# A change to a kernel

A Trainium2 kernel in raw Bass. Each change is traced through the code before it is run; then its result is given, and at the end why.

## The inputs

From the reference program:

~~~python
D_MODEL = 1024
BATCH = 1
SEQ = 256
DEPTH = 2
DEC_BATCH = 8
DEC_SEQ = 1
PAST_LEN = 2048
PAGE_SIZE = 128
D_INNER = D_MODEL
SSM_HEAD_DIM = 64
SSM_HEADS = D_INNER // SSM_HEAD_DIM
SSM_GROUPS = 2
SSM_HPG = SSM_HEADS // SSM_GROUPS
D_STATE = 128
CONV_WIDTH = 4
CONV_DIM = D_INNER + 2 * SSM_GROUPS * D_STATE
SSD_CHUNK = 128
MLA_HEADS = 8
QK_NOPE = 64
QK_ROPE = 32
V_HEAD = 64
Q_LORA = 384
KV_LORA = 256
ROPE_THETA = 10000.0
Q_BLOCK = 128
ATTN_SCALE = (QK_NOPE + QK_ROPE) ** -0.5
PEER_HEADS = 8
N_KEYS = 128
N_EXPERTS = N_KEYS * N_KEYS
PEER_D_KEY = 256
PEER_TOPK = 16
PEER_BLOCK = 128
EPS = 1e-6
_SIZES = (D_MODEL, D_MODEL, D_INNER, CONV_DIM, SSM_HEADS, Q_LORA, KV_LORA, QK_ROPE)
IN_DIM = sum(_SIZES)
SPLIT_POINTS = tuple(int(s) for s in np.cumsum(_SIZES)[:-1])
kernel_name = "hybrid_ssd_mla_peer_step"
~~~

The reference program's inputs, by name, type and shape:

~~~text
x_prompt: float32 [1, 256, 1024]
x_sample: float32 [8, 1, 1024]
cache_latent: float32 [2, 160, 128, 256]
cache_krope: float32 [2, 160, 128, 32]
state_ssm: float32 [2, 8, 2, 8, 64, 128]
state_conv: float32 [2, 8, 3, 1536]
page_table: int32 [8, 16]
norm_mix: float32 [2, 1024]
w_in: float32 [2, 1024, 5296]
b_gate: float32 [2, 2048]
conv_w: float32 [2, 4, 1536]
conv_b: float32 [2, 1536]
dt_bias: float32 [2, 16]
a_log: float32 [2, 16]
d_skip: float32 [2, 16]
ssm_norm: float32 [2, 1024]
w_ssm_proj: float32 [2, 1024, 1024]
q_norm: float32 [2, 384]
w_qb: float32 [2, 384, 768]
kv_norm: float32 [2, 256]
w_kvb: float32 [2, 256, 1024]
w_mla_proj: float32 [2, 512, 1024]
w_out: float32 [2, 1024, 1024]
norm_ffn: float32 [2, 1024]
peer_wq: float32 [2, 1024, 2048]
peer_keys: float32 [2, 8, 2, 128, 128]
peer_u: float32 [2, 16384, 1024]
peer_v: float32 [2, 16384, 1024]
norm_final: float32 [1024]
~~~

## The kernel

This version passes the check below. Parts that the changes do not touch are left out, as marked.

~~~python
from contextlib import ExitStack
from itertools import chain
import numpy as np
import concourse.bass as bass
from concourse import mybir
ALU = mybir.AluOpType
ACT = mybir.ActivationFunctionType
AX = mybir.AxisListType
F32 = mybir.dt.float32
I32 = mybir.dt.int32
U32 = mybir.dt.uint32
D_MODEL, SEQ, DEPTH, SAMPLES = 1024, 256, 2, 8
TOKENS = SEQ + SAMPLES
HEADS, GROUPS, HEAD_DIM, D_STATE, CONV = 16, 2, 64, 128, 4
CONV_DIM = D_MODEL + 2 * GROUPS * D_STATE
A_HEADS, NOPE, ROPE, V_HEAD, Q_LORA, KV_LORA = 8, 64, 32, 64, 384, 256
PAST, PAGE = 2048, 128
PAGES = PAST // PAGE
SCALE = (NOPE + ROPE) ** -0.5
P_HEADS, N_KEYS, TOPK = 8, 128, 16
N_EXPERTS = N_KEYS * N_KEYS
EPS = 1e-6
NEG = -1e30
P = 128
TILES = [(0, P), (P, P), (SEQ, SAMPLES)]
DC = D_MODEL // P
C_DT = 3 * D_MODEL + CONV_DIM
IN_DIM = C_DT + HEADS + Q_LORA + KV_LORA + ROPE
BLOCK = 256
MAIN_BLOCKS = C_DT // BLOCK
TAIL = [(0, 272), (272, 256), (528, 160)]
TAIL_W = IN_DIM - C_DT
T_CQ, T_CKV, T_KR = HEADS, HEADS + Q_LORA, HEADS + Q_LORA + KV_LORA
PAD = CONV - 1
CONV_ROW = PAD + SEQ + CONV * SAMPLES
CONV_OUT = CONV_ROW - PAD
S_COL = PAD + SEQ
CC = CONV_DIM // P
PIECE = PAST // P
PIECES = PAGE // PIECE
RING = 8
PE_SLOTS, VECTOR_SLOTS = (0, 1, 2, 4, 5, 6), (3, 7)
REST = 4
TURNS = (P // RING, P // RING, TOPK // RING)
BEFORE = [sum(TURNS[:t]) for t in range(4)]
U_DONE = [RING * (n + 1) for n in BEFORE]
U_USES = [2 * n for n in BEFORE]
V_USES = [2 * BEFORE[t] + TURNS[t] for t in range(3)] + [2 * BEFORE[3]]
PE_USES = [len(PE_SLOTS) * n for n in BEFORE]
VECTOR_USES = [len(VECTOR_SLOTS) * n for n in BEFORE]
VEC_ROWS = CONV * CC + CC + 2 * DC
CONSTS = {}
# ... lines 53 to 79 left out
CONST_ARRAY = constants()
class Ring:
    def __init__(self, eng, full, free, banks):
        self.eng, self.full, self.free, self.banks = eng, full, free, banks
        self.n, self.base = 0, 0
    def fill(self, ahead=0):
        self.eng.wait_ge(self.free, self.base + self.n + ahead + 1)
        return self.banks[(self.n + ahead) % 4]
    def filled(self, ins):
        ins.then_inc(self.full, 1)
        self.n += 1
    def all_emptied(self):
        self.eng.wait_ge(self.free, self.base + self.n + 4)
    def read(self, ahead=0):
        self.eng.wait_ge(self.full, self.base + self.n + ahead + 1)
        return self.banks[(self.n + ahead) % 4]
    def emptied(self, ins, wait=False, banks=1):
        ins.then_inc(self.free, banks)
        self.n += banks
        if wait:
            self.eng.wait_ge(self.free, self.base + self.n + 4)
    def enter(self, i, per):
        self.base = i * per
        self.per = per
    def leave(self, turns):
        self.base = 0
        self.n += (turns - 1) * self.per
class Own:
    def __init__(self, eng, sem):
        self.eng, self.sem, self.n, self.base = eng, sem, 0, 0
    def then(self, ins):
        ins.then_inc(self.sem, 1)
        self.n += 1
        self.eng.wait_ge(self.sem, self.base + self.n)
    def enter(self, i, per):
        self.base, self.per, self.at = i * per, per, self.n
    def leave(self, turns):
        assert self.n - self.at == self.per, (self.n - self.at, self.per)
        self.base = 0
        self.n += (turns - 1) * self.per
def cut(names, offset=0):
    out = {}
    for name, size in names:
        out[name] = (offset, offset + size)
        offset += size
    return out, offset
ARENA_SSD, A1 = cut([
    ("vrows", 128), ("cstate", CONV_DIM), ("z", DC * TOKENS), ("pad", CC * CONV_ROW), ("conv", CC * CONV_ROW),
    ("sig", CC * CONV_ROW), ("xt", 3 * D_MODEL), ("bt", 2 * 256), ("bcs", 512), ("xdt", 2 * D_MODEL), ("cb", 512),
    ("hpt", 1024), ("y", 3 * D_MODEL),
])
ARENA_SSD["el"] = (ARENA_SSD["sig"][0], ARENA_SSD["sig"][0] + 2048)
# ... lines 132 to 136 left out
s0 = ARENA_SSD["sig"][0]
ARENA_SSD["st"] = (s0, s0 + 2048)
ARENA_SSD["stx"] = ARENA_SSD["xdf"]
ARENA_SSD["stc"] = ARENA_SSD["xde"]
ARENA_SSD["rawt"] = (ARENA_SSD["xdt"][0], ARENA_SSD["xdt"][0] + CONV_DIM)
ARENA_ATT, A2 = cut([
    ("wkt", 2048), ("ck", 2 * 4096), ("cr", 2 * 512), ("kt", 4096 + 512), ("qpt", A_HEADS * TOKENS),
# ... lines 144 to 159 left out
ARENA_PEER, A3 = cut([
    ("ring", RING * D_MODEL), ("keys", 2048), ("keyst", 2048), ("sc", 2048), ("qz", 2 * 576),
    ("cand", 2048), ("hot", 2048), ("top", 256), ("topi", 256), ("topf", 256), ("ctop", 128), ("ctopi", 128),
    ("idx", 3 * P), ("wgt", 3 * P), ("dots", P), ("hr", D_MODEL), ("acc", D_MODEL), ("diag", RING * P), ("zero", P), ("dot8", RING),
    ("s0", 256), ("sel1", 128), ("sel2", 128), ("stage", 16), ("i1", 128), ("settled", 2 * RING + 1),
])
def build(nc, layers, a, out):
    (o_yp, o_ys, o_latp, o_krp, o_ssmp, o_convp, o_lats, o_krs, o_ssms, o_convs) = out
    with ExitStack() as ctx:
        def sb(name, cols, dt=F32):
            return ctx.enter_context(nc.sbuf_tensor(name, [P, cols], dt))
        sems = {}
        def sem(name):
            if name not in sems:
                sems[name] = ctx.enter_context(nc.semaphore(name))
            return sems[name]
        def bc(ap, axis, n):
            u = ap.unsqueeze(axis)
            shape = list(u.shape)
            shape[axis] = n
            return u.to_broadcast(shape)
        def of_layer(name, l):
            ap = a[name]
            rest = "bcdef"[: len(ap.shape) - 1]
            s = ap[bass.ds(l, 1)] if len(ap.shape) == 1 else ap[(bass.ds(l, 1),) + (slice(None),) * len(rest)]
            return s.rearrange(f"a {' '.join(rest)} -> (a {rest[0]}) {' '.join(rest[1:])}")
# ... lines 186 to 189 left out
        sin = cst("sin").rearrange("p (t k) -> p t k", t=3)
        x = sb("x", 3 * D_MODEL)[:, :].rearrange("p (t d) -> p t d", t=3)
        hbuf = sb("h", 3 * D_MODEL)
        h = hbuf[:, :].rearrange("p (t d) -> p t d", t=3)
        shared = sb("ht_tok", 2 * A_HEADS * TOKENS)
# ... lines 195 to 203 left out
        cqt = sb("cqt", 3 * TOKENS)[:, :].rearrange("p (c t) -> p c t", c=3)
        nrow = sb("nrow", D_MODEL)
        kvn = sb("kvn", KV_LORA)
        qn = sb("qn", 3)
        ssmn = sb("ssmn", DC)
        vt = sb("vt", VEC_ROWS)
        hd = sb("hd", 3 * HEADS)
        st = sb("st", 64)
        dtb = sb("dtb", 8 * 48)
        acs = sb("acs", 64)
# ... lines 214 to 224 left out
        ps = ctx.enter_context(nc.psum_tensor("ps", [P, 8, 512], F32))
        def place(table):
            return lambda name: arena[:, table[name][0]:table[name][1]]
        ssd, mla, peer = place(ARENA_SSD), place(ARENA_ATT), place(ARENA_PEER)
        zt = ssd("z").rearrange("p (c t) -> p c t", c=DC)
        yt = zt
        pad = ssd("pad").rearrange("p (c t) -> p c t", c=CC)
        conv = ssd("conv").rearrange("p (c t) -> p c t", c=CC)
        sig = ssd("sig").rearrange("p (c t) -> p c t", c=CC)
        zsig = ssd("sig")[:, 0:DC * TOKENS].rearrange("p (c t) -> p c t", c=DC)
        xt = ssd("xt").rearrange("p (t d) -> p t d", t=3)
        bt = ssd("bt").rearrange("p (t n) -> p t n", t=2)
        bcs = ssd("bcs")
        xdt = ssd("xdt").rearrange("p (t d) -> p t d", t=2)
        cb = ssd("cb").rearrange("p (k l) -> p k l", k=4)
        hpt = ssd("hpt").rearrange("p (g q) -> p g q", g=2)
        y = ssd("y").rearrange("p (t d) -> p t d", t=3)
        el = ssd("el").rearrange("p (h l) -> p h l", h=HEADS)
        xde = ssd("xde")
        hs = ssd("hs")
        xdf = ssd("xdf").rearrange("p (t d) -> p t d", t=2)
        stt = ssd("st").rearrange("p (s c n) -> p s c n", s=2, c=DC)
        stx = ssd("stx").rearrange("p (s c n) -> p s c n", s=2, c=DC)
        stc = ssd("stc")
        rawt = ssd("rawt")
        wkv = mla("wkv").rearrange("p (c n) -> p c n", c=2)
        wkt = mla("wkt").rearrange("p (h r) -> p h r", h=A_HEADS)
        ck = mla("ck").rearrange("p (s j r) -> p s j r", s=2, j=PIECE)
        cr = mla("cr").rearrange("p (s j r) -> p s j r", s=2, j=PIECE)
        kt = mla("kt")[:, 0:4096].rearrange("p (c j t) -> p c j t", c=2, j=PIECE)
        krt = mla("kt")[:, 4096:4608].rearrange("p (q t) -> p q t", q=4)
        qpt = mla("qpt").rearrange("p (h t) -> p h t", h=A_HEADS)
        ql = mla("ql").rearrange("p (c h t) -> p c h t", c=2, h=A_HEADS)
        qpad = mla("qpad").rearrange("p (b q h) -> p b q h", b=SAMPLES, q=4)
        qnt = mla("qnt").rearrange("p (h t) -> p h t", h=A_HEADS)
        wqb = mla("wqb").rearrange("p (c n) -> p c n", c=3)
        sc = mla("s").rearrange("p (h t) -> p h t", h=A_HEADS)
        pt = mla("pt").rearrange("p (k h t) -> p k h t", k=2, h=A_HEADS)
        ot = mla("ot").rearrange("p (c t) -> p c t", c=4)
# ... lines 264 to 276 left out
        ea, dec, decf, nacs, tmp16, eend = (ex[:, 32 * k:32 * k + 32].rearrange("p (t h) -> p t h", t=2) for k in range(6))
        exs4 = exs[:, :].rearrange("p (c k b) -> p c k b", c=DC, k=2)
        dtx3 = dtx[:, :].rearrange("p (c b) -> p c b", c=DC)
        ysm3 = ysm[:, :].rearrange("p (c b) -> p c b", c=DC)
        ss, rt, rs = st[:, 0:3], st[:, 3:6], st[:, 6:9]
        ss6, rt6, rs6 = st[:, 9:15], st[:, 15:21], st[:, 21:27]
        wblock = lambda s, chunks, cols: wring[:, s * DC * 272:s * DC * 272 + chunks * cols].rearrange(
            "p (c n) -> p c n", c=chunks)
# ... lines 285 to 292 left out
        i1 = peer("i1").bitcast(U32)
        sel1, sel2, dots, hr, acc, zero, dot8 = (peer(n) for n in ("sel1", "sel2", "dots", "hr", "acc", "zero", "dot8"))
        idx = peer("idx").bitcast(I32).rearrange("p (t k) -> p t k", t=3)
        wgt = peer("wgt").rearrange("p (t k) -> p t k", t=3)
# ... lines 297 to 299 left out
        def turns_of(eng, t):
            if t < 2:
                with eng.Fori(0, TURNS[t]) as i:
                    yield i
            else:
                yield from range(TURNS[t])
        def pairs_of_turns(eng, t):
            if t < 2:
                with eng.Fori(0, TURNS[t] // 2) as i:
                    yield i
            else:
                yield from range(TURNS[t] // 2)
# ... lines 312 to 315 left out
        def of_layer_out(ap, l):
            rest = "bcdef"[: len(ap.shape) - 1]
            return ap[(bass.ds(l, 1),) + (slice(None),) * len(rest)].rearrange(f"a {' '.join(rest)} -> (a {rest[0]}) {' '.join(rest[1:])}")
        def span(used):
            numbers = [s.num for s in used.values()]
            assert len(numbers) == max(numbers) - min(numbers) + 1
            return range(min(numbers), max(numbers) + 1)
        with nc.Block() as block:
            @block.sync
            def _(sp):
                sp.dma_start(consts[:, :], a["consts"]).then_inc(sem("first_loads"), 16)
                sp.dma_start(x[:, 0:2, :], a["x_prompt"].rearrange("o (t p) d -> p (o t) d", p=P)).then_inc(sem("first_loads"), 16)
                sp.wait_ge(sem("x_zeroed"), 1)
                sp.dma_start(x[0:SAMPLES, 2, :], a["x_sample"].rearrange("b o d -> (b o) d")).then_inc(sem("first_loads"), 16)
                with nc.allow_non_contiguous_dma(reason="page numbers, once"):
                    for b in range(SAMPLES):
                        sp.dma_start(page_idx[:, b:b + 1], bc(a["page_table"][b, :], 1, PIECES).rearrange(
                            "g (r o) -> g r o", o=1)).then_inc(sem("first_loads"), 16)
                sp.wait_ge(sem("first_loads"), 16 * (3 + SAMPLES))
            @block.vector
            def _(dve):
                dve.memset(x[:, 2, :], 0.0).then_inc(sem("x_zeroed"), 1)
                dve.memset(layer_off[:, :], 0.0).then_inc(sem("off_zeroed"), 1)
                dve.wait_ge(sem("first_loads"), 16 * (3 + SAMPLES))
                dve.tensor_copy(pagef[:, 0:SAMPLES], page_idx[:, 0:SAMPLES]).then_inc(sem("pagef"), 1)
                dve.wait_ge(sem("pagef"), 1)
                dve.tensor_scalar(pagef[:, SAMPLES:], pagef[:, 0:SAMPLES], float(PIECES), cst("piece"),
                                  ALU.mult, ALU.add).then_inc(sem("pagef"), 1)
                dve.wait_ge(sem("pagef"), 2)
        nc.all_engine_barrier(sems_to_clear=span(sems))
        with nc.Fori(0, layers) as layer:
            with nc.Block() as block:
                @block.tensor
                def _(pe):
# ... lines 350 to 353 left out
                    def next_block(chunks, cols, base=None):
                        n = state["n"]
                        pe.wait_ge(sem(f"block{n % 2}_loads"), (0 if base is None else base) + 16 * (n // 2 + 1))
                        state["n"] += 1
                        state["fresh"] = True
                        return wblock(n % 2, chunks, cols)
                    def product(dst, w, rhs, chunks, start=True, stop=True):
                        for c in range(chunks):
                            last = pe.matmul(dst, w(c), rhs(c), start=start and c == 0, stop=stop and c == chunks - 1)
                            if state["fresh"]:
                                last.then_inc(sem("blocks_begun"), 1)
                                state["fresh"] = False
                        return last
                    def turn(dst, src, rows):
                        return pe.transpose(dst, src, ident[0:rows, 0:rows])
                    def turn_narrow(dst, src, rows):
                        return pe.matmul(dst, src, ident[0:rows, 0:rows], start=True, stop=True)
                    def feature_major(src, chunks=DC):
                        for c in range(chunks):
                            b = aux.fill()
                            for t, (t0, rows) in enumerate(TILES):
                                last = turn(ps[:, b, t0:t0 + rows], src(t)[0:rows, :].rearrange("p (q c) -> p c q", c=chunks)[:, c, :], rows)
                            aux.filled(last)
                    pe.wait_ge(sem("vec_loads"), 48)
                    b = aux.fill()
                    aux.filled(turn(ps[:, b, 0:VEC_ROWS], ssd("vrows")[0:VEC_ROWS, :], VEC_ROWS))
                    pe.wait_ge(sem("h_ready"), 1)
                    feature_major(lambda t: h[:, t, :])
# ... lines 382 to 395 left out
                    for c in range(CC):
                        last = turn(ps[:, b, c * 24:c * 24 + 24], ssd("cstate")[0:24, c * P:(c + 1) * P], 24)
                    aux.filled(last)
                    for first, cols in TAIL:
# ... lines 400 to 461 left out
                    for t in range(2):
# ... lines 463 to 470 left out
                        for g in range(GROUPS):
                            pe.wait_ge(sem("mix_ready"), 2 * t + g + 1)
                            b = aux.fill()
                            for e in range(8):
                                hh = 8 * g + e
                                last = pe.matmul(ps[:, b, e * 64:(e + 1) * 64], el[:, hh, :], xdt[:, t, hh * 64:(hh + 1) * 64], start=True, stop=True)
                            aux.filled(last)
                            if t == 1:
# ... lines 479 to 603 left out
                        def some(n):
                            for _ in range(n):
                                next(rest, None)
# ... lines 607 to 715 left out
                    for t in range(3):
# ... lines 717 to 731 left out
                        for half in range(2):
                            aux.filled(pe.matmul(ps[0:outs, banks[half], :], close[0:rows, 0:outs], acc[0:rows, half * 512:(half + 1) * 512],
                                                 start=False, stop=True, skip_group_check=True))
                @block.vector
                def _(dve):
# ... lines 737 to 742 left out
                    def copy_out(dst, cols, rows=P):
                        b = aux.read()
                        aux.emptied(dve.tensor_copy(dst, ps[0:rows, b, 0:cols]))
                    def copy4(dst, rows=P):
                        copy_out(dst, 512, rows)
                    def rstd(total, mean, root, inverse, width, square_sem, root_sem):
                        dve.wait_ge(sem(square_sem), 1)
                        dve.tensor_scalar(mean, total, 1.0 / width, EPS, ALU.mult, ALU.add).then_inc(sem(square_sem + "_mean"), 1)
                        dve.wait_ge(sem(root_sem), 1)
                        then(dve.reciprocal(inverse, root))
# ... lines 753 to 757 left out
                    dve.nop().then_inc(sem("vt_ready"), 1)
                    rstd(ss, ss, rt, rs, D_MODEL, "x_squares", "x_root")
                    dve.wait_ge(sem("nrow_load"), 16)
                    for t in range(3):
# ... lines 762 to 828 left out
                    for t in range(2):
                        then(dve.tensor_tensor(heads(xdt[:, t, :]), heads(xt[:, t, :]), bc(dt[:, t, :], 2, 64), ALU.mult))
                    dve.wait_ge(sem("decays_ready"), 1)
                    dve.tensor_tensor(heads(xde), heads(xdt[:, 0, :]), bc(dec[:, 0, :], 2, 64), ALU.mult).then_inc(sem("xde_ready"), 1)
                    for t in range(2):
                        last = dve.tensor_tensor(heads(xdf[:, t, :]), heads(xdt[:, t, :]), bc(decf[:, t, :], 2, 64), ALU.mult)
                    last.then_inc(sem("xdf_ready"), 1)
                    for g in range(GROUPS):
# ... lines 837 to 850 left out
                            aux.emptied(dve.tensor_tensor(yg, yg, ps[:, b, :], ALU.add), wait=True)
                            if t == 1:
                                b = aux.read()
                                aux.emptied(dve.tensor_tensor(xt[:, 1, g * 512:(g + 1) * 512].rearrange("p (e k) -> p e k", e=8),
                                                              ps[:, b, :].rearrange("p (e k) -> p e k", e=8), bc(ea[:, 1, 8 * g:8 * g + 8], 2, 64), ALU.mult), wait=True)
                                then(dve.tensor_tensor(yg, yg, xt[:, 1, g * 512:(g + 1) * 512], ALU.add))
                    dve.nop().then_inc(sem("el_used"), 1)
                    b = aux.read()
                    aux.emptied(dve.tensor_copy(dtt[0:HEADS, 0:16], ps[0:HEADS, b, 0:16]))
                    b = aux.read()
                    aux.emptied(dve.tensor_copy(exs[:, :], ps[:, b, 0:DC * 16]), wait=True)
                    then(dve.tensor_tensor(dtx3, xsamp[:, 0:DC, :], exs4[:, :, 0, :], ALU.mult))
                    dve.nop().then_inc(sem("dtx_ready"), 1)
                    per_group = lambda ap: ap.rearrange("p (g c n) -> p g c n", g=GROUPS, c=4)
                    for s in range(SAMPLES):
                        b = aux.read()
                        cmat = bc(ps[:, b, 0:256].rearrange("p (g n) -> p g n", g=GROUPS), 2, 4)
                        new = stt[:, s % 2, :, :]
                        dve.wait_ge(sem("state_decayed"), s + 1)
                        dve.tensor_tensor(new, new, stx[:, s % 2, :, :], ALU.add).then_inc(sem("state_ready"), 1)
                        dve.wait_ge(sem("state_ready"), s + 1)
                        aux.emptied(dve.tensor_tensor(per_group(stc), per_group(new.rearrange("p c n -> p (c n)")), cmat, ALU.mult), wait=True)
                        dve.tensor_reduce(ysm3[:, :, s:s + 1], stc.rearrange("p (c n) -> p c n", c=DC), AX.X, ALU.add).then_inc(sem("state_used"), 1)
                        dve.wait_ge(sem("state_used"), s + 1)
                    dve.nop().then_inc(sem("ys_ready"), 1)
                    for q in range(2):
                        b = aux.read()
                        yg = y[0:SAMPLES, 2, q * 512:(q + 1) * 512]
                        aux.emptied(dve.tensor_tensor(yg, yg, ps[0:SAMPLES, b, :], ALU.add), wait=True)
                    dve.tensor_tensor(y, y, h, ALU.mult).then_inc(sem("y_gated"), 1)
                    rstd(ss6, ss6, rt6, rs6, D_MODEL // GROUPS, "y_squares", "y_root")
                    for t in range(3):
                        for g in range(GROUPS):
                            yg = y[:, t, g * 512:(g + 1) * 512]
                            last = dve.tensor_scalar(yg, yg, rs6[:, 2 * t + g:2 * t + g + 1], None, ALU.mult)
# ... lines 886 to 892 left out
                    dve.wait_ge(sem("lat_squares"), 1)
                    lsq, lrt, lrs = st[:, 27:33], st[:, 33:39], st[:, 39:45]
                    dve.tensor_scalar(lsq[:, 0:3], lsq[:, 0:3], 1.0 / Q_LORA, EPS, ALU.mult, ALU.add)
                    dve.tensor_scalar(lsq[:, 3:6], lsq[:, 3:6], 1.0 / KV_LORA, EPS, ALU.mult, ALU.add).then_inc(sem("lat_squares_mean"), 1)
# ... lines 897 to 963 left out
                    def page_copies():
                        for n, (c, q) in enumerate([(c, q) for c in range(2) for q in range(4)]):
                            if n % 2 == 0:
                                copy4(kt[:, c, 4 * q:4 * q + 4, :].rearrange("p j t -> p (j t)"))
                                yield
                        copy4(krt.rearrange("p q t -> p (q t)"))
                        yield
                    def queries_of(token, number):
                        dve.tensor_copy(qb, ql[:, :, :, token].rearrange("p c h o -> p c (h o)"))
                        dve.tensor_copy(qpb, qpad[:, number, :, :].rearrange("p o q h -> p (o q) h")).then_inc(sem("qb_ready"), 1)
# ... lines 974 to 1028 left out
                    for q in range(4):
                        copy4(keyst[:, 4 * q:4 * q + 4, :].rearrange("p k d -> p (k d)"))
                    rstd(st[:, 45:48], st[:, 45:48], st[:, 48:51], st[:, 51:54], D_MODEL, "px_squares", "px_root")
                    dve.wait_ge(sem("ffn_row_load"), 16)
                    for t in range(3):
                        last = dve.scalar_tensor_tensor(out=h[:, t, :], in0=x[:, t, :], scalar=st[:, 51 + t:52 + t], in1=nrow[:, :], op0=ALU.mult, op1=ALU.mult)
                    last.then_inc(sem("ph_ready"), 1)
                    for c in range(DC):
# ... lines 1037 to 1078 left out
                    def of_tile(t):
                        return (P, P_HEADS) if t < 2 else (64, 1)
                    def scores_there(t):
                        dve.wait_ge(sem("wide_free"), 4 + marks["wq"] + (4 * (t + 1) if t < 2 else 9))
                    def best_keys(t):
                        rows, nh = of_tile(t)
                        for k0 in range(0, 2 * nh, 2):
                            sixteen(*[(top[0:rows, 16 * k:16 * k + 16], topi[0:rows, 16 * k:16 * k + 16], keysc[0:rows, k, :]) for k in (k0, k0 + 1)])
                    def pair_of(ap, t):
                        rows, nh = of_tile(t)
                        return ap[0:rows, 0:2 * nh * TOPK].rearrange("p (h s k) -> p s h k", s=2, k=TOPK)
                    def grid_of(ap, t):
                        rows, nh = of_tile(t)
                        return ap[0:rows, 0:nh * TOPK * TOPK].rearrange("p (h i j) -> p h i j", h=nh, i=TOPK)
                    def candidates(t):
                        rows, nh = of_tile(t)
                        dve.tensor_copy(topf[0:rows, 0:2 * nh * TOPK], topi[0:rows, 0:2 * nh * TOPK]).then_inc(sem("scores_used"), 1)
                        then(dve.tensor_tensor(grid_of(cand, t), bc(pair_of(top, t)[:, 0], 3, TOPK), bc(pair_of(top, t)[:, 1], 2, TOPK), ALU.add))
                    def best_pairs(t):
                        rows, nh = of_tile(t)
                        for k0 in range(0, nh, 2):
                            sixteen(*[(ctop[0:rows, 16 * k:16 * k + 16], ctopi[0:rows, 16 * k:16 * k + 16], cand[0:rows, 256 * k:256 * k + 256])
                                      for k in range(k0, min(k0 + 2, nh))])
# ... lines 1102 to 1121 left out
                    def experts_and_weights(t):
                        rows, nh = of_tile(t)
                        n16 = nh * TOPK
                        w = wgt[0:rows, t, 0:n16].rearrange("p (h k) -> p h k", h=nh)
                        then(dve.scalar_tensor_tensor(out=sel1[0:rows, 0:n16], in0=sel1[0:rows, 0:n16], scalar=float(N_KEYS), in1=sel2[0:rows, 0:n16], op0=ALU.mult, op1=ALU.add))
                        then(dve.tensor_scalar(sel1[0:rows, 0:n16], sel1[0:rows, 0:n16], layer_off[0:rows, 1:2], None, ALU.add))
                        dve.tensor_copy(idx[0:rows, t, 0:n16], sel1[0:rows, 0:n16]).then_inc(sem("idx_ready"), 1)
                        dve.wait_ge(sem("idx_ready"), t + 1)
                        dve.wait_ge(sem("experts_exp"), t + 1)
                        then(dve.tensor_reduce(sel2[0:rows, 0:nh], w, AX.X, ALU.add))
                        then(dve.reciprocal(sel2[0:rows, 16:16 + nh], sel2[0:rows, 0:nh]))
                        then(dve.tensor_tensor(w, w, bc(sel2[0:rows, 16:16 + nh], 2, TOPK), ALU.mult))
                    def inputs_turn(t, i):
                        rows = P if t < 2 else 64
                        tokens = h[0:rows, t, :] if t < 2 else hr[0:rows, :]
                        if t < 2:
                            own.enter(i, 1)
                        for k in range(RING):
                            dve.wait_ge(sem(f"slot{k}_loads"), i * 16 + 16 * (U_USES[t] + 1))
                            dve.tensor_tensor_reduce(ring[0:rows, k, :], ring[0:rows, k, :], tokens, 1.0, 0.0, ALU.mult, ALU.add,
                                                     dot8[0:rows, k:k + 1]).then_inc(sem("rows_dotted"), 1)
                        dve.wait_ge(sem("rows_dotted"), i * RING + (U_DONE[t] + RING))
                        then(dve.tensor_copy(dots[0:rows, bass.ds(i * RING, RING)], dot8[0:rows, :]))
                    def outputs_turn(t, i, between=iter(())):
                        rows, table, outs = (P, ident, P) if t < 2 else (64, cst("mod8"), SAMPLES)
                        for n, k in enumerate(PE_SLOTS):
                            dve.wait_ge(sem("tensor_slots_used"), i * len(PE_SLOTS) + (PE_USES[t] + n + 1))
                            dve.tensor_scalar(diag[0:rows, k, 0:outs], table[0:rows, 0:outs], wgt[0:rows, t, bass.ds(i * RING + k, 1)], None, ALU.mult).then_inc(sem("diag_ready"), 1)
                        for n, k in enumerate(VECTOR_SLOTS):
                            dve.wait_ge(sem(f"slot{k}_loads"), i * 16 + 16 * (V_USES[t] + 1))
                            dve.wait_ge(sem("vector_slots_used"), i * len(VECTOR_SLOTS) + (VECTOR_USES[t] + len(VECTOR_SLOTS) + n))
                            dve.scalar_tensor_tensor(out=acc[0:rows, :], in0=ring[0:rows, k, :], scalar=wgt[0:rows, t, bass.ds(i * RING + k, 1)],
                                                     in1=acc[0:rows, :], op0=ALU.mult, op1=ALU.add).then_inc(sem("vector_slots_used"), 1)
                            next(between, None)
                    scores_there(0)
                    best_keys(0)
                    candidates(0)
                    best_pairs(0)
                    for _ in chain(keys_of_pairs(0, 0), keys_of_pairs(0, 1)):
                        pass
                    experts_and_weights(0)
                    for t in range(3):
                        rows, n16 = (P, P) if t < 2 else (64, TOPK)
                        for i in turns_of(dve, t):
                            inputs_turn(t, i)
                        if t < 2:
                            own.leave(TURNS[t])
                        dve.nop().then_inc(sem("dots_ready"), 1)
                        then(dve.memset(acc[0:rows, :], 0.0))
                        dve.wait_ge(sem("gelu_ready"), t + 1)
                        then(dve.tensor_tensor(wgt[0:rows, t, 0:n16], wgt[0:rows, t, 0:n16], dots[0:rows, 0:n16], ALU.mult))
                        if t == 0:
                            scores_there(1)
                            with dve.Fori(0, P_HEADS) as i:
                                outputs_turn(t, i, sixteen_of_two(i, top, topi, keysc.rearrange("p k n -> p (k n)"), N_KEYS))
                            candidates(1)
                            with dve.Fori(P_HEADS, TURNS[0] - REST) as i:
                                outputs_turn(t, i, sixteen_of_two(i - P_HEADS, ctop, ctopi, cand, TOPK * TOPK))
                            rest = chain(keys_of_pairs(1, 0), keys_of_pairs(1, 1))
                        elif t == 1:
                            scores_there(2)
                            with dve.Fori(0, TURNS[1] - REST) as i:
                                outputs_turn(t, i)
                            def samples_choice():
                                best_keys(2)
                                yield
                                candidates(2)
                                best_pairs(2)
                                yield
# ... lines 1191 to 1207 left out
                def _(act):
                    wide = Ring(act, sem("wide_full"), sem("wide_free"), (0, 1, 2, 3))
                    act.nop().then_inc(sem("wide_free"), 4)
                    def squares(junk, src, total, last=None):
                        ins = act.activation(junk, src, ACT.Square, accum_out=total)
                        if last:
                            ins.then_inc(sem(last), 1)
                    def root(dst, mean, name):
                        act.wait_ge(sem(f"{name}_squares_mean"), 1)
                        act.activation(dst, mean, ACT.Sqrt).then_inc(sem(f"{name}_root"), 1)
# ... lines 1218 to 1257 left out
                    act.activation(hd[:, HEADS:2 * HEADS], hd[:, HEADS:2 * HEADS], ACT.Exp)
                    act.activation(dte, dte, ACT.Exp, scale=-1.0).then_inc(sem("dt_exp"), 1)
                    act.wait_ge(sem("dtw_ready"), 1)
                    act.activation(dtl, dtw, ACT.Ln).then_inc(sem("dt_log"), 1)
# ... lines 1262 to 1268 left out
                        if t == 1:
                            act.wait_ge(sem("aux_full"), marks["ydiag0"])
                        for q in range(4):
                            b = wide.read()
                            for k in range(4):
                                hh = 4 * q + k
                                last = act.activation(el[:, hh, :], ps[:, b, k * P:(k + 1) * P], ACT.Exp, bias=nacs[:, t, hh:hh + 1])
                            wide.emptied(last)
                    act.wait_ge(sem("dtx_ready"), 1)
                    for s in range(SAMPLES):
                        if s >= 2:
                            act.wait_ge(sem("state_ready"), s - 1)
                        b = wide.read()
                        for k in range(DC):
                            g = k // 4
                            last = act.activation(stx[:, s % 2, k, :], ps[:, b, g * P:(g + 1) * P], ACT.Copy, scale=dtx3[:, k, s:s + 1])
                        wide.emptied(last)
                        act.wait_ge(sem(f"state_load{s % 2}"), 16 * (s // 2 + 1))
                        for k in range(DC):
                            last = act.activation(stt[:, s % 2, k, :], stt[:, s % 2, k, :], ACT.Copy, scale=exs4[:, k, 1, s:s + 1])
                        last.then_inc(sem("state_decayed"), 1)
                    act.wait_ge(sem("y_gated"), 1)
                    for t in range(3):
                        for g in range(GROUPS):
                            squares(h[:, t, g * 512:(g + 1) * 512], y[:, t, g * 512:(g + 1) * 512], ss6[:, 2 * t + g:2 * t + g + 1], "y_squares" if (t, g) == (2, 1) else None)
                    root(rt6, ss6, "y")
                    lsq, lrt = st[:, 27:33], st[:, 33:39]
                    act.wait_ge(sem("wide_free"), 4 + marks["tail"])
                    for t in range(3):
                        squares(h[:, t, 0:Q_LORA], tok[:, t, T_CQ:T_CKV], lsq[:, t:t + 1])
                        squares(h[:, t, 512:512 + KV_LORA], tok[:, t, T_CKV:T_KR], lsq[:, 3 + t:4 + t], "lat_squares" if t == 2 else None)
                    root(lrt, lsq, "lat")
                    for hh in range(A_HEADS):
                        b = wide.read()
                        wide.emptied(act.copy(qnt[0:NOPE, hh, :], ps[0:NOPE, b, 0:TOKENS]))
                    for t, (t0, rows) in enumerate(TILES):
                        b = wide.read()
# ... lines 1306 to 1310 left out
                    for t in range(2):
                        act.wait_ge(sem("scores_max"), t + 1)
                        for hh in range(A_HEADS):
                            last = act.activation(sc[:, hh, 0:P * (t + 1)], sc[:, hh, 0:P * (t + 1)], ACT.Exp, scale=SCALE, bias=anm[:, hh:hh + 1], accum_out=asum[:, hh:hh + 1])
                        last.then_inc(sem("scores_exp"), 1)
                    def page_copy(n):
                        c, q = n // 2, 2 * (n % 2) + 1
                        b = wide.read()
                        wide.emptied(act.copy(kt[:, c, 4 * q:4 * q + 4, :].rearrange("p j t -> p (j t)"), ps[:, b, :]))
                    def sample(s, turn_no, more):
                        if more:
                            for n in range(2):
                                page_copy(n)
                        act.wait_ge(sem("max_ready"), turn_no * 2 + s + 1)
                        act.activation(srow[0:A_HEADS, :], srow[0:A_HEADS, :], ACT.Exp, scale=SCALE, bias=sneg[0:A_HEADS, :],
                                       accum_out=ssum[0:A_HEADS, :]).then_inc(sem("sample_exp"), 1)
                        if more:
                            for n in range(2, 4):
                                page_copy(n)
# ... lines 1330 to 1340 left out
                    for t in range(3):
                        squares(h[:, t, :], x[:, t, :], st[:, 45 + t:46 + t], "px_squares" if t == 2 else None)
                    root(st[:, 48:51], st[:, 45:48], "px")
                    with act.Fori(0, 4) as i:
                        wide.enter(i, 4)
# ... lines 1346 to 1349 left out
                    def scores_out(t):
                        if t:
                            act.wait_ge(sem("scores_used"), t)
                        for q in range(4 if t < 2 else 1):
                            b = wide.read()
                            cols, rows = (512, P) if t < 2 else (256, 64)
                            wide.emptied(act.copy(keysc.rearrange("p k n -> p (k n)")[0:rows, q * 512:q * 512 + cols], ps[0:rows, b, 0:cols]))
                    def weights(t):
                        rows, n16 = (P, P) if t < 2 else (64, TOPK)
                        act.wait_ge(sem("experts_shifted"), t + 1)
                        act.activation(wgt[0:rows, t, 0:n16], wgt[0:rows, t, 0:n16], ACT.Exp).then_inc(sem("experts_exp"), 1)
                    def gelu(t):
                        rows, n16 = (P, P) if t < 2 else (64, TOPK)
                        act.wait_ge(sem("dots_ready"), t + 1)
                        act.activation(dots[0:rows, 0:n16], dots[0:rows, 0:n16], ACT.Gelu).then_inc(sem("gelu_ready"), 1)
# ... lines 1365 to 1374 left out
                def _(sp):
                    vr = ssd("vrows")
                    sp.dma_start(vr[0:CONV * CC, :], of_layer("conv_w", layer).rearrange("k (c p) -> (k c) p", p=P)).then_inc(sem("vec_loads"), 16)
                    sp.dma_start(vr[CONV * CC:CONV * CC + CC, :], of_layer("conv_b", layer).rearrange("(c p) -> c p", p=P)).then_inc(sem("vec_loads"), 16)
# ... lines 1379 to 1381 left out
                    def load_block(src, chunks, cols, base=None):
                        n = count[0]
                        if n >= 2 or base is not None:
                            sp.wait_ge(sem("blocks_begun"), n if base is None else base + n)
                        sp.dma_start(wblock(n % 2, chunks, cols), src).then_inc(sem(f"block{n % 2}_loads"), 16)
                        count[0] += 1
# ... lines 1388 to 1419 left out
                def _(pool):
# ... lines 1421 to 1424 left out
                    pool.tensor_copy(page_idx[:, SAMPLES:], pagef[:, 0:SAMPLES]).then_inc(sem("pool_pages"), 1)
                    pool.wait_ge(sem("pool_pages"), 2)
                    pool.dma_start(wkv, of_layer("w_kvb", layer).rearrange("(c p) n -> p c n", p=P)).then_inc(sem("wkv_load"), 16)
                    pool.dma_start(ssd("cstate")[0:PAD * SAMPLES, :], of_layer("state_conv", layer).rearrange("b k c -> (b k) c")).then_inc(sem("cstate_load"), 16)
                    pool.dma_start(of_layer_out(o_convs, layer)[:, 0:PAD - 1, :], of_layer("state_conv", layer)[:, 1:PAD, :]).then_inc(sem("stores"), 16)
                    pool.wait_ge(sem("rawt_ready"), 1)
                    pool.dma_start(of_layer_out(o_convp, layer)[0, :, :], rawt[0:PAD, :]).then_inc(sem("stores"), 16)
                    pool.dma_start(of_layer_out(o_convs, layer)[:, PAD - 1, :], rawt[PAD:PAD + SAMPLES, :]).then_inc(sem("rawt_stores"), 16)
                    pool.wait_ge(sem("stores"), 32)
                    pool.wait_ge(sem("rawt_stores"), 16)
                    pool.nop().then_inc(sem("rawt_stored"), 1)
                    pool.wait_ge(sem("hs_ready"), 1)
                    pool.dma_start(of_layer_out(o_ssmp, layer)[0].rearrange("g e p n -> (g e p) n").rearrange("(c q) n -> q c n", q=P),
                                 hs.rearrange("p (c n) -> p c n", c=DC)).then_inc(sem("stores"), 16)
                    h0 = of_layer("state_ssm", layer).rearrange("b g e p n -> b (g e p) n").rearrange("b (c q) n -> b q c n", q=P)
                    h1 = of_layer_out(o_ssms, layer).rearrange("b g e p n -> b (g e p) n").rearrange("b (c q) n -> b q c n", q=P)
                    pool.wait_ge(sem("el_used"), 1)
                    for b in range(SAMPLES + 2):
                        if b >= 2:
                            pool.wait_ge(sem("state_ready"), b - 1)
                            pool.dma_start(h1[b - 2], stt[:, b % 2, :, :]).then_inc(sem(f"state_store{b % 2}"), 16)
                        if b < SAMPLES:
                            if b >= 2:
                                pool.wait_ge(sem(f"state_store{b % 2}"), 16 * (b // 2))
                                pool.wait_ge(sem("state_used"), b - 1)
                            pool.dma_start(stt[:, b % 2, :, :], h0[b]).then_inc(sem(f"state_load{b % 2}"), 16)
                    pool.wait_ge(sem("y_gated"), 1)
                    for s in range(2):
                        pool.wait_ge(sem(f"state_store{s}"), 16 * (SAMPLES // 2))
                    pool.dma_start(wqb, of_layer("w_qb", layer).rearrange("(p c) n -> p c n", c=3)).then_inc(sem("wqb_load"), 16)
                    pool.wait_ge(sem("lat_ready"), 1)
                    pool.dma_start(of_layer_out(o_latp, layer)[0].rearrange("(t p) r -> p t r", p=P), lat[:, 0:2, :]).then_inc(sem("stores"), 16)
                    pool.dma_start(of_layer_out(o_lats, layer)[:, 0, :], lat[0:SAMPLES, 2, :]).then_inc(sem("stores"), 16)
                    pool.dma_start(of_layer_out(o_krp, layer)[0].rearrange("(t p) r -> p t r", p=P), kpe[:, 0:2, :]).then_inc(sem("stores"), 16)
                    pool.dma_start(of_layer_out(o_krs, layer)[:, 0, :], kpe[0:SAMPLES, 2, :]).then_inc(sem("stores"), 16)
                    pool.wait_ge(sem("scan_done"), 1)
                    for s in range(2):
                        pool.wait_ge(sem(f"state_store{s}"), 16 * (SAMPLES // 2))
                    pool.wait_ge(sem("nrow_used"), 1)
                    pool.dma_start(nrow[:, :], of_layer("norm_ffn", layer).partition_broadcast(P)).then_inc(sem("ffn_row_load"), 16)
                    pool.wait_ge(sem("queries_done"), 1)
                    for b in range(SAMPLES):
                        s = b % 2
                        if b >= 2:
                            pool.wait_ge(sem("aux_full"), marks["att"] + 12 * (b - 1))
                        for dst, src in ((ck, pages), (cr, kropes)):
                            pool.indirect_dma_start(dst[:, s, :, :].rearrange("p j r -> p (j r)"), None, src,
                                                    bass.IndirectOffsetOnAxis(ap=page_idx[:, SAMPLES + b:SAMPLES + b + 1], axis=0)).then_inc(sem(f"pages{s}_loads"), 16)
                    for s in range(2):
                        pool.wait_ge(sem(f"pages{s}_loads"), 32 * (SAMPLES // 2))
                    pool.wait_ge(sem("attention_done"), 1)
                    pool.dma_start(keys, of_layer("peer_keys", layer).rearrange("h s k d -> k (h s) d")).then_inc(sem("keys_load"), 16)
                    tables = [a[name].rearrange("l n d -> (l n) d") for name in ("peer_u", "peer_v")]
                    pool.memset(settled, 0.0).then_inc(sem("settled_zeroed"), 1)
                    pool.wait_ge(sem("settled_zeroed"), 1)
                    def outputs_used(turn, t, k):
                        name, slots, uses = (("tensor_slots_used", PE_SLOTS, PE_USES) if k in PE_SLOTS else
                                             ("vector_slots_used", VECTOR_SLOTS, VECTOR_USES))
                        return sem(name), turn * len(slots) + (uses[t] + slots.index(k) + 1)
                    def inputs_used(turn, t, k):
                        return sem("rows_dotted"), turn * RING + (U_DONE[t] - RING + k + 1)
# ... lines 1486 to 1495 left out
                                    if used_before is not None:
                                        pool.wait_ge(*used_before(k))
                                    step = slice(u * RING + k, u * RING + k + 1)
                                    pool.tensor_tensor(settled[:, step], settled[:, 2 * RING:], settled[:, 2 * RING:], ALU.add)
                                    pool.indirect_dma_start(ring[0:rows, k, :], None, table,
                                                            bass.IndirectOffsetOnAxis(ap=stage[0:rows, step], axis=0)).then_inc(sem(f"slot{k}_loads"), 16)
                        staged[0] += TURNS[t]
                    staged = [0]
                    for t in range(3):
                        pool.wait_ge(sem("idx_ready"), t + 1)
                        gather(t, tables[0], inputs_used, (lambda k: outputs_used(0, t, k)) if t else None)
                        gather(t, tables[1], outputs_used, lambda k: inputs_used(0, t + 1, k))
                    for k in range(RING):
                        pool.wait_ge(sem(f"slot{k}_loads"), 16 * V_USES[3])
                    pool.wait_ge(sem("stores"), 16 * 7)
                    for name in ("cstate_load", "wqb_load", "wkv_load", "ffn_row_load", "keys_load"):
                        pool.wait_ge(sem(name), 16)
                    for s in range(2):
                        pool.wait_ge(sem(f"state_load{s}"), 16 * (SAMPLES // 2))
                    pool.dma_reset(span(sems))
            nc.all_engine_barrier(sems_to_clear=span(sems))
        with nc.Block() as block:
            @block.sync
            def _(sp):
                sp.dma_start(nrow[:, :], a["norm_final"].partition_broadcast(P)).then_inc(sem("nrow_load"), 16)
                sp.wait_ge(sem("h_ready"), 1)
                sp.dma_start(o_yp.rearrange("o (t p) d -> p (o t) d", p=P), h[:, 0:2, :]).then_inc(sem("y_stores"), 16)
                sp.dma_start(o_ys.rearrange("b o d -> (b o) d"), h[0:SAMPLES, 2, :]).then_inc(sem("y_stores"), 16)
                sp.wait_ge(sem("y_stores"), 32)
            @block.scalar
            def _(act):
                for t in range(3):
                    last = act.activation(h[:, t, :], x[:, t, :], ACT.Square, accum_out=ss[:, t:t + 1])
                last.then_inc(sem("x_squares"), 1)
                act.wait_ge(sem("x_squares_mean"), 1)
                act.activation(rt, ss, ACT.Sqrt).then_inc(sem("x_root"), 1)
            @block.vector
            def _(dve):
                dve.wait_ge(sem("x_squares"), 1)
                dve.tensor_scalar(ss, ss, 1.0 / D_MODEL, EPS, ALU.mult, ALU.add).then_inc(sem("x_squares_mean"), 1)
                dve.wait_ge(sem("x_root"), 1)
                dve.reciprocal(rs, rt).then_inc(sem("vector_steps"), 1)
                dve.wait_ge(sem("vector_steps"), 1)
                dve.wait_ge(sem("nrow_load"), 16)
                for t in range(3):
                    last = dve.scalar_tensor_tensor(out=h[:, t, :], in0=x[:, t, :], scalar=rs[:, t:t + 1], in1=nrow[:, :], op0=ALU.mult, op1=ALU.mult)
                last.then_inc(sem("h_ready"), 1)
_INPUTS = ["x_prompt", "x_sample", "cache_latent", "cache_krope", "state_ssm", "state_conv", "page_table",
# ... lines 1544 to 1546 left out
_OUTPUTS = [(1, SEQ, D_MODEL), (SAMPLES, 1, D_MODEL), (DEPTH, 1, SEQ, KV_LORA), (DEPTH, 1, SEQ, ROPE),
# ... lines 1548 to 1550 left out
def kernel(**inputs):
# ... lines 1552 to 1555 left out
    for name in _INPUTS + ["consts"]:
        arr = CONST_ARRAY if name == "consts" else np.ascontiguousarray(inputs[name])
        arrays["in_" + name] = arr
        args[name] = nc.dram_tensor("in_" + name, arr.shape, mybir.dt.from_np(arr.dtype), kind="ExternalInput").ap()
    outs = [nc.dram_tensor(f"out_{i}", s, F32, kind="ExternalOutput").ap() for i, s in enumerate(_OUTPUTS)]
# ... lines 1561 to 1564 left out
~~~

## The check

Each version is built for the chip and then run in the instruction-level simulator with its race detector on. The run must end, and the outputs must be finite and agree with the reference within bounds. A version can fail by a data race, a semaphore race, a deadlock, NaN or inf, wrong values, a read of memory that it has not written, or a refusal by the build. The simulator fills memory that was never written with NaN and refuses most reads of bytes that still belong to an earlier tile.

## Change 1, to the kernel above

~~~diff
--- before.py
+++ after.py
@@ -243,7 +243,7 @@
         xde = ssd("xde")
         hs = ssd("hs")
         xdf = ssd("xdf").rearrange("p (t d) -> p t d", t=2)
-        stt = ssd("st").rearrange("p (s c n) -> p s c n", s=2, c=DC)
+        places = [ssd(name)[:, k * D_MODEL:(k + 1) * D_MODEL].rearrange("p (c n) -> p c n", c=DC) for name in ("st", "xdt") for k in range(2)]
         stx = ssd("stx").rearrange("p (s c n) -> p s c n", s=2, c=DC)
         stc = ssd("stc")
         rawt = ssd("rawt")
@@ -865,7 +865,7 @@
                     for s in range(SAMPLES):
                         b = aux.read()
                         cmat = bc(ps[:, b, 0:256].rearrange("p (g n) -> p g n", g=GROUPS), 2, 4)
-                        new = stt[:, s % 2, :, :]
+                        new = places[s % 4]
                         dve.wait_ge(sem("state_decayed"), s + 1)
                         dve.tensor_tensor(new, new, stx[:, s % 2, :, :], ALU.add).then_inc(sem("state_ready"), 1)
                         dve.wait_ge(sem("state_ready"), s + 1)
@@ -1162,12 +1162,12 @@
                     experts_and_weights(0)
                     for t in range(3):
                         rows, n16 = (P, P) if t < 2 else (64, TOPK)
+                        then(dve.memset(acc[0:rows, :], 0.0))
                         for i in turns_of(dve, t):
                             inputs_turn(t, i)
                         if t < 2:
                             own.leave(TURNS[t])
                         dve.nop().then_inc(sem("dots_ready"), 1)
-                        then(dve.memset(acc[0:rows, :], 0.0))
                         dve.wait_ge(sem("gelu_ready"), t + 1)
                         then(dve.tensor_tensor(wgt[0:rows, t, 0:n16], wgt[0:rows, t, 0:n16], dots[0:rows, 0:n16], ALU.mult))
                         if t == 0:
@@ -1283,9 +1283,9 @@
                             g = k // 4
                             last = act.activation(stx[:, s % 2, k, :], ps[:, b, g * P:(g + 1) * P], ACT.Copy, scale=dtx3[:, k, s:s + 1])
                         wide.emptied(last)
-                        act.wait_ge(sem(f"state_load{s % 2}"), 16 * (s // 2 + 1))
+                        act.wait_ge(sem(f"state_load{s % 4}"), 16 * (s // 4 + 1))
                         for k in range(DC):
-                            last = act.activation(stt[:, s % 2, k, :], stt[:, s % 2, k, :], ACT.Copy, scale=exs4[:, k, 1, s:s + 1])
+                            last = act.activation(places[s % 4][:, k, :], places[s % 4][:, k, :], ACT.Copy, scale=exs4[:, k, 1, s:s + 1])
                         last.then_inc(sem("state_decayed"), 1)
                     act.wait_ge(sem("y_gated"), 1)
                     for t in range(3):
@@ -1439,18 +1439,18 @@
                     h0 = of_layer("state_ssm", layer).rearrange("b g e p n -> b (g e p) n").rearrange("b (c q) n -> b q c n", q=P)
                     h1 = of_layer_out(o_ssms, layer).rearrange("b g e p n -> b (g e p) n").rearrange("b (c q) n -> b q c n", q=P)
                     pool.wait_ge(sem("el_used"), 1)
-                    for b in range(SAMPLES + 2):
-                        if b >= 2:
-                            pool.wait_ge(sem("state_ready"), b - 1)
-                            pool.dma_start(h1[b - 2], stt[:, b % 2, :, :]).then_inc(sem(f"state_store{b % 2}"), 16)
-                        if b < SAMPLES:
-                            if b >= 2:
-                                pool.wait_ge(sem(f"state_store{b % 2}"), 16 * (b // 2))
-                                pool.wait_ge(sem("state_used"), b - 1)
-                            pool.dma_start(stt[:, b % 2, :, :], h0[b]).then_inc(sem(f"state_load{b % 2}"), 16)
+                    for b in range(4):
+                        pool.dma_start(places[b], h0[b]).then_inc(sem(f"state_load{b}"), 16)
+                    for b in range(SAMPLES):
+                        pool.wait_ge(sem("state_ready"), b + 1)
+                        pool.dma_start(h1[b], places[b % 4]).then_inc(sem(f"state_store{b % 4}"), 16)
+                        if 1 <= b < 5:
+                            pool.wait_ge(sem(f"state_store{b - 1}"), 16)
+                            pool.wait_ge(sem("state_used"), b)
+                            pool.dma_start(places[b - 1], h0[b + 3]).then_inc(sem(f"state_load{b - 1}"), 16)
                     pool.wait_ge(sem("y_gated"), 1)
-                    for s in range(2):
-                        pool.wait_ge(sem(f"state_store{s}"), 16 * (SAMPLES // 2))
+                    for s in range(4):
+                        pool.wait_ge(sem(f"state_store{s}"), 16 * (SAMPLES // 4))
                     pool.dma_start(wqb, of_layer("w_qb", layer).rearrange("(p c) n -> p c n", c=3)).then_inc(sem("wqb_load"), 16)
                     pool.wait_ge(sem("lat_ready"), 1)
                     pool.dma_start(of_layer_out(o_latp, layer)[0].rearrange("(t p) r -> p t r", p=P), lat[:, 0:2, :]).then_inc(sem("stores"), 16)
@@ -1458,8 +1458,6 @@
                     pool.dma_start(of_layer_out(o_krp, layer)[0].rearrange("(t p) r -> p t r", p=P), kpe[:, 0:2, :]).then_inc(sem("stores"), 16)
                     pool.dma_start(of_layer_out(o_krs, layer)[:, 0, :], kpe[0:SAMPLES, 2, :]).then_inc(sem("stores"), 16)
                     pool.wait_ge(sem("scan_done"), 1)
-                    for s in range(2):
-                        pool.wait_ge(sem(f"state_store{s}"), 16 * (SAMPLES // 2))
                     pool.wait_ge(sem("nrow_used"), 1)
                     pool.dma_start(nrow[:, :], of_layer("norm_ffn", layer).partition_broadcast(P)).then_inc(sem("ffn_row_load"), 16)
                     pool.wait_ge(sem("queries_done"), 1)
@@ -1510,8 +1508,8 @@
                     pool.wait_ge(sem("stores"), 16 * 7)
                     for name in ("cstate_load", "wqb_load", "wkv_load", "ffn_row_load", "keys_load"):
                         pool.wait_ge(sem(name), 16)
-                    for s in range(2):
-                        pool.wait_ge(sem(f"state_load{s}"), 16 * (SAMPLES // 2))
+                    for s in range(4):
+                        pool.wait_ge(sem(f"state_load{s}"), 16 * (SAMPLES // 4))
                     pool.dma_reset(span(sems))
             nc.all_engine_barrier(sems_to_clear=span(sems))
         with nc.Block() as block:
~~~

### Trace

1. The hunks in order:
 - `places` replaces `stt`: four [128, 8, 128] views, two on `st`, two on `xdt`.
 - DVE uses `new = places[s % 4]`.
 - The memset of `acc` moves above the dotting turns.
 - ACT waits `state_load{s % 4}` and scales `places[s % 4]`.
 - Pool's load and store loop is rewritten, with `state_load0..3` and `state_store0..3`; the wait after `y_gated` covers four semaphores at 32.
 - A second store wait after `scan_done` is removed.
 - The final load wait covers four semaphores at 32.

2. Shapes. `st` is `(s0, s0 + 2048)` and `xdt` is cut as `2 * D_MODEL`, so both split into two 1024-column halves. Each is viewed as c=8, n=128, the shape that `stt[:, s % 2, :, :]` had. `h0[b]` is q, c, n = 128, 8, 128. `new` in `new.rearrange("p c n -> p (c n)")` still has three dims. Every printed `stt` use is replaced. No SBUF is added.

3. Is `xdt` dead when Pool loads `places[2]` and `places[3]`? With the cut sums, `vrows` to `bcs` take 128 + 1536 + 2112 + 3·3492 + 3072 + 512 + 512 = 18348, so `xdt` is columns 18348 to 20396 and `st` 10760 to 12808. The printed readers of `xdt` are DVE (`xde`, `xdf`) and PE (`el[:, hh, :], xdt[:, t, ...]`).
 - PE's last such matmul is t=1, g=1. It fills an aux bank which DVE adds with `aux.emptied(..., wait=True)` before `dve.nop().then_inc(sem("el_used"), 1)`. The nop is sequencer-only, so it alone proves no completion; the wait before it does, as does the `then` on the last `yg` add. The Trainium skill's PSUM page states that matmuls start and complete in program order, so the earlier groups are covered too.
 - DVE's `xdf` reads precede those adds on a strict FIFO engine, and the adds' completion is waited for.
 Pool waits `el_used` before the four loads, so these readers are closed. PE lines 479 to 603 are left out and not guessed at.

4. Is the other name on these bytes, `rawt`, finished? It covers 1536 columns of `xdt`. Its DMA readers are the `stores` and `rawt_stores` DMAs. Pool runs `pool.wait_ge(sem("stores"), 32)` and `pool.wait_ge(sem("rawt_stores"), 16)` before reaching the new loads. Closed by those two waits on the same queue. The offsets of `hs`, `xde` and `xdf` are left out; all are made while `xdt` is still read, as `xdf` is computed from it and `el` is multiplied with it.

5. Pool's loop by hand. Loads 0 to 3 raise `state_load0..3` to 16.
 - b=0: `state_ready` ≥ 1, store 0 from place 0.
 - b=1: `state_ready` ≥ 2, store 1; then `state_store0` ≥ 16 and `state_used` ≥ 1; load sample 4 into place 0.
 - b=2: store 2; `state_store1`, used ≥ 2; load 5 into place 1.
 - b=3: store 3; used ≥ 3; load 6 into place 2.
 - b=4: `state_ready` ≥ 5, store 4 from place 0; `state_store3` ≥ 16, used ≥ 4; load 7 into place 3.
 - b=5, 6, 7: stores from places 1, 2, 3.
 Is there a cycle? `state_ready` = 5 needs load 4, issued at b=1; 8 needs load 7, issued at b=4. Each load precedes the wait that needs it.

6. Are places overwritten early? Load 4 needs sample 0's store landed and its product read. `state_used` = 1 comes from the reduce after the multiply with `wait=True`, so both readers of `new` are done. For load 7, `state_used` ≥ 4 covers sample 3. ACT at s=4 waits `state_load0` ≥ 32 before scaling place 0, and at s=7 `state_load3` ≥ 32. DVE waits `state_decayed` ≥ s + 1. Every write has its wait.

7. Can two DMAs share a semaphore in flight? The DMA page of the Trainium skill warns that partial counts of overlapping DMAs may mix. `state_load0`: the second DMA is issued only after `state_used` ≥ 1, which follows ACT's wait for 16. `state_store0`: waited at 16 in trip b=1, the second issued at b=4. `state_store3`: waited at b=4, second at b=7. None overlap.

8. `stx` keeps two slots. ACT at s ≥ 2 waits `state_ready` ≥ s - 1, the add of sample s-2, the slot's last reader. With s=2 that is 1, with s=7 it is 6. ACT running further ahead through four places does not loosen this.

9. What may write over `xdt` and `st` while the last stores read? Pool's wait after `y_gated` takes all four `state_store` at 16·2 = 32, matching two stores each. `wqb` is loaded after it. Page loads into `cr` (10240 to 11264), which meets `st`, follow on the same queue. The removed wait repeated those values with no store issued between, so it ordered nothing more for Pool. The attention tables beyond `qpt` (ending at 17984) are left out, so which of them meets `xdt` is not visible; tiles made from `wqb` wait for a load issued after the stores.

10. The `acc` memset. PE reads `acc` in the closing matmul of tile t-1, `close[0:rows, 0:outs], acc[...]`. Could the earlier memset overtake it? The skipped stretch, `inputs_turn`, waits only `slot{k}_loads` and its own `rows_dotted`. The slot loads follow `outputs_used`, counting the slot matmuls, not the closing one. So the moved span supplied no order with the close; whatever orders it stands in the end of the loop body, partly left out, and precedes both positions. At t=0 there is no earlier close.

11. Counters. `then` now runs before `own.enter(i, 1)`, whose `at` is set from the current n; one `then` per turn satisfies `leave`. The base is 0 at the memset. Accumulation into `acc` starts in `outputs_turn`, after the waited memset, and `inputs_turn` does not touch `acc`. The nop for `dots_ready` still follows the waited copy into `dots`.

12. End of layer: each `state_load` gets two DMAs, 32, as waited. `span(sems)` includes new names, made on first use in one sequence. The total count cannot be formed, but growth is four.

13. No fault follows from the printed lines. The riskiest access is the load of `places[2]` and `places[3]` over `xdt`, closed by `el_used` behind waited aux reads; the hidden attention layout is the residual doubt. The forecast is a pass.

Verdict before the run: it passes the check (chance of passing: 85 in 100).

### Result

The version passed the check.

## Why change 1 passed

A near version deadlocked:

~~~text
DeadlockException: Deadlock detected!
simulate(): machine quiescent with 14 timeline(s) still parked — deadlock:
  Core 0: PL waits for an instruction of its own.
  The program has branches, so an instruction said to be still to come may never run.
  Core 0: PL is stuck at I-5341 (EventSemaphore, just before kernel.py:1464): state_store0 (Sem210) is 32 and must be >= 64. PL I-5264 (DMACopy, kernel.py:1446) adds 16 on each pass of its loop, and PL is stuck in that loop at I-5341; 1 more instruction would add to it.
  Core 0: SP is stuc
~~~

From that version to this one:

~~~diff
--- before.py
+++ after.py
@@ -1163,4 +1163,5 @@
                     for t in range(3):
                         rows, n16 = (P, P) if t < 2 else (64, TOPK)
+                        then(dve.memset(acc[0:rows, :], 0.0))
                         for i in turns_of(dve, t):
                             inputs_turn(t, i)
@@ -1168,5 +1169,4 @@
                             own.leave(TURNS[t])
                         dve.nop().then_inc(sem("dots_ready"), 1)
-                        then(dve.memset(acc[0:rows, :], 0.0))
                         dve.wait_ge(sem("gelu_ready"), t + 1)
                         then(dve.tensor_tensor(wgt[0:rows, t, 0:n16], wgt[0:rows, t, 0:n16], dots[0:rows, 0:n16], ALU.mult))
@@ -1459,6 +1459,4 @@
                     pool.dma_start(of_layer_out(o_krs, layer)[:, 0, :], kpe[0:SAMPLES, 2, :]).then_inc(sem("stores"), 16)
                     pool.wait_ge(sem("scan_done"), 1)
-                    for s in range(2):
-                        pool.wait_ge(sem(f"state_store{s}"), 16 * (SAMPLES // 2))
                     pool.wait_ge(sem("nrow_used"), 1)
                     pool.dma_start(nrow[:, :], of_layer("norm_ffn", layer).partition_broadcast(P)).then_inc(sem("ffn_row_load"), 16)
~~~

The change could most easily break in its semaphore totals. Eight stores now go to four semaphores, `state_store{b % 4}`, so each receives two DMAs, 32 per layer, where two semaphores used to receive four each, 64. The wait after `y_gated` was rewritten to `16 * (SAMPLES // 4)` over `range(4)` and is reachable.

The near version kept the later pair after `scan_done`, `pool.wait_ge(sem(f"state_store{s}"), 16 * (SAMPLES // 2))`. It asks 64 of a semaphore that stops at 32. The message says exactly this: `state_store0` "is 32 and must be >= 64". The stores that could add more, I-5264 and one other, run again only on the next pass of a loop whose present pass Pool cannot finish. The passing version deletes that wait. Its ordering is already given by the earlier wait at 32, since no store on those semaphores is issued between the two. The only other difference, the place of the `acc` memset, is on DVE and touches no `state_store` semaphore.

The deciding rule, that a wait must not exceed the total its increments can reach, comes from the code's counts and the message. The DMA page gives the step of 16 per completed DMA.

Data reuse holds too: each reload waits for its place's store and for `state_used`, and `el_used` stands before the loads over `xdt`.

The trace in hindsight. The forecast was right. Step 5 with the totals in steps 9 and 12 decided it: two stores and two loads per semaphore, 32.

Step 9 is false in "The removed wait repeated those values": those values were 32, while the removed lines asked 64 of `state_store0` and `state_store1`. Deleting or lowering them was necessary, not merely harmless.

Step 10 is false in "waits only": `inputs_turn` also waits through `then(dve.tensor_copy(dots...` on DVE's own semaphore. That wait gives no order with PE. Step 10 also has `outputs_used` "counting the slot matmuls"; for slots 3 and 7 it counts DVE's own steps on `vector_slots_used`.

Step 4's placing of `hs`, step 9's attention layout and step 10's order with PE's closing matmul rested on left-out lines. The pass settles these in the simulator only; the chip was not run.

To carry over. When DMAs are spread over more semaphores, recount every wait on those names, deleted and later ones included, against the new total per semaphore. A leftover threshold of 64 on a semaphore that now ends at 32 hangs the queue.
